# A change to a kernel

A Trainium2 kernel in raw Bass. Each change is traced through the code before it is run; then its result is given, and at the end why.

## The inputs

From the reference program:

~~~python
D_MODEL = 1024
BATCH = 1
SEQ = 512
DEPTH = 1
GRID_W = 64
CTX_LEN = 256
N_MIXERS = 2
N_A_LAYERS = (DEPTH + N_MIXERS - 1) // N_MIXERS
N_B_LAYERS = DEPTH // N_MIXERS
POOL_WINDOWS = (2, 4, 8, 16)
POOL_GROUPS = 4
POOL_GROUP_DIM = D_MODEL // POOL_GROUPS
NA_HEADS = 16
NA_HEAD_DIM = D_MODEL // NA_HEADS
WIN_H = 8
WIN_W = 16
COL_BAND = 2 * WIN_W
D_FF = 2816
CONV_W = 3
ADA_CHUNKS = 6
EPS = 1e-6
NEG_INF = -1e30
DEPTH_2 = 2
N_GDN_LAYERS = (DEPTH_2 + N_MIXERS - 1) // N_MIXERS
N_GLA_LAYERS = DEPTH_2 // N_MIXERS
CHUNK = 64
CONV_K = 4
GDN_HEADS = 8
GDN_DK = 128
GDN_DV = 256
GDN_KEY = GDN_HEADS * GDN_DK
GDN_VAL = GDN_HEADS * GDN_DV
GDN_QKV = 2 * GDN_KEY + GDN_VAL
GDN_IN = GDN_QKV + GDN_VAL + 2 * GDN_HEADS
GLA_HEADS = 4
GLA_DK = 128
GLA_DV = 256
GLA_KEY = GLA_HEADS * GLA_DK
GLA_VAL = GLA_HEADS * GLA_DV
GLA_RANK = 16
GLA_GATE_NORM = 16.0
GLA_IN = 2 * GLA_KEY + 2 * GLA_VAL + GLA_RANK
DEEP_ALPHA = (2.0 * DEPTH_2) ** 0.25
LN_EPS = 1e-5
RMS_EPS = 1e-6
def setup_inputs(seed=0):
    out = dict(first_inputs(seed))
    for name, value in second_inputs(seed + 1).items():
        if name != "x":
            out[name + "_2"] = value
    return out
def setup_inputs(seed=0):
    import zlib
    import numpy as np
    out = dict(_drawn_inputs(seed))
    spreads = {}
    factors = {'mix_pre_g': 3.259,
     'mix_post_g': 3.391,
     'ffn_pre_g': 2.707,
     'ffn_post_g': 3.387,
     'ffn_conv_b': 6.656,
     'gdn_norm_w_2': 8.0,
     'gla_b_gk_2': 6.773,
     'gla_norm_w_2': 8.0}
    for name, (base, spread) in spreads.items():
        noise = np.random.default_rng([zlib.crc32(name.encode()), seed]).standard_normal(out[name].shape)
        drawn = base * np.exp(spread * noise) if base else spread * noise
        out[name] = __import__('jax').numpy.asarray(drawn.astype(out[name].dtype))
    for name, factor in factors.items():
        out[name] = (out[name] * factor).astype(out[name].dtype)
    return out
~~~

## The kernel

This version passes the check below. Parts that the changes do not touch are left out, as marked.

~~~python
import concourse.bass as bass
from concourse import mybir
from concourse.alu_op_type import AluOpType as ALU
from contextlib import ExitStack
P = 128
T, D = 512, 1024
TT, KD = T // P, D // P
DFF = 2816
FC = DFF // P
POOL_GROUPS, POOL_WINDOWS = 4, (2, 4, 8, 16)
GDIM = D // POOL_GROUPS
BAND = P + 16
# ... lines 13 to 18 left out
EPS, LN_EPS = 1e-6, 1e-5
# ... lines 20 to 37 left out
NSCAL = 11
O_BANK = (6, 0, 2, 4)
GC, BSC, RK, RKI, KEG, KDS, VSC, GL, QA, QS, GLOG = range(NSCAL)
# ... lines 41 to 46 left out
def build(nc, a, out, debug=None):
# ... lines 48 to 70 left out
    scal = at("scal", CONST + 5920, [NSCAL, TT, H])
    stat = at("stat", CONST + 7328, [8, 8])
# ... lines 73 to 166 left out
    with ExitStack() as ctx:
        ps = ctx.enter_context(nc.psum_tensor("ps", [P, 8, 512], f32))
        made = {}
        def S(name):
            if name not in made:
                made[name] = ctx.enter_context(nc.semaphore(name))
            return made[name]
# ... lines 174 to 313 left out
        def _(pool):
# ... lines 315 to 343 left out
            nc.gpsimd.memset(tinv[:], 0.0).then_inc(S("tinv_zero"), 1)
            def mask_rows(i):
                pool.wait_ge(gc_read[i // 2], 16)
                nc.gpsimd.tensor_tensor(attn[:, i], attn[:, i], mask_add[:].unsqueeze(1).broadcast_to([P, H, P]), ALU.add)\
                    .then_inc(S("rows_masked"), 1)
            pool.wait_ge(S("gates_ready"), 1)
            mask_rows(0)
            mask_rows(1)
            low(U_GIN + 3, 0, wh[:, 1, :], wl[:, 1, :])
            mask_rows(2)
            mask_rows(3)
            low(U_GIN + 4, 1, wh[:, 0, :], wl[:, 0, :])
            with pool.Fori(U_GIN // 2 + 3, END_GOUT // 2) as i:
                low_pair(i, True)
            low(END_GOUT, 0, wh_gout[:], wl_end[:])
            low(U_LIN, 1, wh[:, 1, :], wl[:, 1, :])
            with pool.Fori(U_LIN // 2 + 1, UNITS // 2) as i:
                low_pair(i)
            pool.wait_ge(hi_done, UNITS)
            nc.gpsimd.tensor_tensor(wl_last[:], raw[:, (UNITS - 1) % 2, :], wh_last[:].bitcast(f32), ALU.subtract)\
                .then_inc(unit_split, 1)
        @block.scalar
        def _(act):
            def high(u, s, nth, w=None, used=None):
                act.wait_ge(raw_full[s], (nth + 1) * 16)
                if not (isinstance(u, int) and u < 2):
                    act.wait_ge(w_used, u - 1 if used is None else used)
                nc.scalar.activation(wh[:, s if w is None else w, :], raw[:, s, :], ACT.Copy).then_inc(hi_done, 1)
            def high_at(first, i, s, crossed=False):
                slot = (first + s) % 2
                high(first + s + i * 2, slot, i + (first + s) // 2, 1 - slot if crossed else slot)
            def high_end(u, hi):
                act.wait_ge(raw_full[u % 2], (u // 2 + 1) * 16)
                nc.scalar.activation(hi, raw[:, u % 2, :], ACT.Copy).then_inc(hi_done, 1)
                high(u + 1, (u + 1) % 2, (u + 1) // 2, w_slot(u + 1), u - 1)
            sums = [0]
            def scratch_free():
                if sums[0]:
                    act.wait_ge(S("squares_summed"), sums[0])
                sums[0] += 1
# ... lines 384 to 393 stand in the diff
                nc.scalar.activation(xth[:, :, tt * P:(tt + 1) * P],
                                     bank2(b).rearrange("p (k n) -> p k n", n=P), ACT.Copy).then_inc(S("parts_hi"), 1)
            def square_sum_about(tt):
                scratch_free()
                nc.scalar.activation(junk_ln[:], xres[:, tt, :], ACT.Square, bias=mv[:, tt, 0:1], accum_out=mv[:, tt, 1:2])\
                    .then_inc(S("squares_summed"), 1)
            def layer_norm_sums(first, split=None):
                for tt in range(TT):
                    act.wait_ge(S("ln_mean"), first + tt + 1)
                    square_sum_about(tt)
                    root(mv[:, tt, 1:2])
                    if split and tt >= 1:
                        split(tt - 1)
                if split:
                    split(TT - 1)
            def row(dst, src, name):
                act.dma_start(dst, src.partition_broadcast(P)).then_inc(S(name), 16)
            act.dma_start(rows[KD:KD + LH, 0, :], a["gla_b_gk_2"][0].rearrange("(k n) -> k n", n=P)).then_inc(S("rows_in"), 16)
            ada_cols = a["ada_b"][0].rearrange("(k n) -> k n", n=P)
            act.dma_start(rows[12:14, 0, :], a["gdn_norm_w_2"][0].rearrange("(k n) -> k n", n=P)).then_inc(S("rows_in"), 16)
            act.dma_start(rows[14:30, 0, :], ada_cols[0:2 * KD, :]).then_inc(S("rows_in"), 16)
            act.dma_start(rows[30:46, 0, :], ada_cols[3 * KD:5 * KD, :]).then_inc(S("rows_in"), 16)
            act.dma_start(rows[46:54, 0, :], a["mix_pre_g"][0].rearrange("(k n) -> k n", n=P)).then_inc(S("rows_in"), 16)
            act.dma_start(rows[54:62, 0, :], a["ffn_pre_g"][0].rearrange("(k n) -> k n", n=P)).then_inc(S("rows_in"), 16)
            cw = a["ffn_conv_w"][0].rearrange("j (k n) -> (j k) n", n=P)
            cb = a["ffn_conv_b"][0].rearrange("(k n) -> k n", n=P)
            nch = 2 * FC
            act.dma_start(rows[0:2 * nch, 1, :], cw[0:2 * nch, :]).then_inc(S("rows_in"), 16)
            act.dma_start(rows[0:nch, 2, :], cw[2 * nch:3 * nch, :]).then_inc(S("rows_in"), 16)
            act.dma_start(rows[nch:2 * nch, 2, :], cb).then_inc(S("rows_in"), 16)
            act.dma_start(rows[:, 3, :], a["gdn_conv_w_2"][0].rearrange("j (k n) -> (j k) n", n=P)).then_inc(S("rows_in"), 16)
            act.dma_start(vec_rows[0:1, :], a["pool_scale"]).then_inc(S("rows_in"), 16)
            act.dma_start(vec_rows[32:33, :], a["mix_post_g"]).then_inc(S("rows_in"), 16)
            act.dma_start(pool_band[:].rearrange("p g n -> p (g n)"), a["pool_band"]).then_inc(S("band_in"), 16)
            act.wait_ge(S("prepared"), 4)
            for half in range(2):
                c = 2 * D + half * 512
                act.dma_start(gate_bias[32 * half:32 * half + 1, 0:512], a["ada_b"][:, c:c + 512]).then_inc(S("post_in"), 16)
            act.wait_ge(S("rows_turned"), 1)
            nc.scalar.activation(c_col[:], ps[:, 6, 0:KD], ACT.Silu).then_inc(S("c_silu"), 1)
            for tt in range(TT):
                act.wait_ge(S("x_in"), 16 * TT)
                square_sum(junk[:], xres[:, tt, :], stat[:, 0, tt:tt + 1])
            root(stat[:, 0, 0:TT])
            act.wait_ge(S("inverse_done"), 1)
            for tt in range(TT):
                nc.scalar.activation(xn[:, tt, :], xres[:, tt, :], ACT.Copy, scale=stat[:, 0, tt:tt + 1]).then_inc(S("xn_done"), 1)
# ... lines 441 to 449 left out
            def norm_square(what, tt):
                act.wait_ge(S("y_mm") if what == "y" else S("x1_done"), tt + 1)
                square_sum(junk[:], bank2(mixed_bank(tt)) if what == "y" else xres[:, tt, :],
                           stat[:, 1 if what == "y" else 2, tt:tt + 1])
            def norm_root(what, tt):
                root(stat[:, 1 if what == "y" else 2, tt:tt + 1])
            def norm_scale(tt):
                act.wait_ge(S("inverse_done"), 2 + NORM_ORDER.index(("u", tt)))
                act.wait_ge(S("pool_mm"), POOL_GROUPS + KD)
                nc.scalar.activation(xn[:, tt, :], xres[:, tt, :], ACT.Copy, scale=stat[:, 2, tt:tt + 1]).then_inc(S("xn_done"), 1)
# ... lines 460 to 489 left out
            for k in range(0, KD, 2):
                nc.scalar.activation(pooled[:, k + 1, :], pooled[:, k + 1, :], ACT.Identity, scale=mod_cols[:, SC2, k + 1:k + 2],
                                     bias=mod_cols[:, SH2, k + 1:k + 2]).then_inc(S("pooled_written"), 1)
# ... lines 493 to 499 left out
            def conv_middle(i, s, sub):
# ... lines 501 to 507 left out
                nc.scalar.activation(conv_out[:, s, sub, :], ps[:, 2 * s + sub, :], ACT.Identity,
                                     scale=conv_taps[:, 0, ds(chunk + 2 * FC, 1)],
                                     bias=conv_taps[:, 1, ds(chunk + 2 * FC, 1)]).then_inc(S("conv_mid"), 1)
# ... lines 511 to 535 left out
                .then_inc(S("masks_in"), 16)
            with act.Fori(0, DOWN // 2 - 1) as i:
                for s in range(2):
                    high_at(U_DOWN + 2, i, s)
            high_end(END_DOWN, wh_down[:])
            for tt in range(TT):
                act.wait_ge(S("proj_mm"), tt + 1)
                square_sum(junk_f[:], bank2(2 * tt), stat[:, 3, tt:tt + 1])
                root(stat[:, 3, tt:tt + 1])
                if tt >= 1:
                    parts_high(0, tt - 1, 2 * (tt - 1))
            parts_high(0, TT - 1, 2 * (TT - 1))
            high(U_GIN + 1, (U_GIN + 1) % 2, (U_GIN + 1) // 2, w_slot(U_GIN + 1))
            act.wait_ge(S("x2_done"), TT)
            for tt in range(TT):
                act.dma_start(x_spill[tt * P:(tt + 1) * P, :], xres[:, tt, :]).then_inc(S("x_spilled"), 16)
            row(alog_dt[:, 0, :], a["gdn_a_log_2"][0], "alog_in")
            row(alog_dt[:, 1, :], a["gdn_dt_bias_2"][0], "alog_in")
            def high_gin(n):
                high(U_GIN + n, (U_GIN + n) % 2, (U_GIN + n) // 2, w_slot(U_GIN + n))
            def conv_first(n, sub):
                piece = 2 * n + sub
                if sub == 0:
                    act.wait_ge(S("qkv_half"), n + 1)
                else:
                    act.wait_ge(w_used, U_GIN + n + 1)
                if n >= 9:
                    act.wait_ge(S("v_turned"), 2 * (n - 8))
                act.wait_ge(S("conv_silu"), max(piece - 1, 0))
                act.wait_ge(S("cols_done"), 3)
                ch = (8, 0, 16)[min(n // 4, 2)] + 2 * (n % 4 if n < 8 else n - 8) + sub
                nc.scalar.activation(conv_v[:, sub, :], ps[:, piece_bank(piece), :], ACT.Copy,
                                     scale=gdn_taps[:, 3, ch:ch + 1]).then_inc(S("tap3"), 1)
            def silu(n, sub):
                act.wait_ge(S("qkv_conv"), 2 * n + sub + 1)
                dst = qkt[:, 1 - n // 4, 2 * (n % 4) + sub, :] if n < 8 else conv_v[:, sub, :]
                nc.scalar.activation(dst, conv_v[:, sub, :], ACT.Silu).then_inc(S("conv_silu"), 1)
            def square(n):
                act.wait_ge(S("conv_silu"), 2 * n + 2)
                nc.scalar.activation(squares[:, n], qkt[:, 1 - n // 4, 2 * (n % 4):2 * (n % 4) + 2, :], ACT.Square).then_inc(S("sq_done"), 1)
# ... lines 576 to 581 stand in the diff
                    dd = nc.scalar.activation(attn[:, i, h, :], attn[:, i, h, :], ACT.Exp, bias=scal[:, QA, i, h:h + 1])
                dd.then_inc(S("dec_exp"), 1)
            def prod_copy(i, level):
                act.wait_ge(S("p1_mm"), 4 * (i // 2) + i % 2 + 1 + (2 if level == 6 else 0))
                p1 = bank2(4 + 2 * (i % 2)).rearrange("p (h n) -> p h n", n=P)
                if level == 6:
                    nc.scalar.activation(prods[i % 2][64:128, :, 0:64], p1[64:128, :, 0:64], ACT.Copy).then_inc(S("prod_done"), 1)
                else:
                    nc.scalar.activation(prods[i % 2][:, :, 0:32], p1[:, :, 0:32], ACT.Copy).then_inc(S("prod_done"), 1)
            act.wait_ge(S("ba_mm"), 1)
            act.wait_ge(S("parts_lo"), 1 * TT)
            nc.scalar.activation(ba_cols[:], ps[:, 3, :], ACT.Copy).then_inc(S("ba_exp"), 1)
            conv_first(0, 0)
            act.wait_ge(S("ba_ready"), 1)
            nc.scalar.activation(ba_tmp[:, 0], ba_tmp[:, 0], ACT.Exp, scale=-1.0).then_inc(S("ba_exp"), 1)
            nc.scalar.activation(ba_tmp[:, 2], ba_tmp[:, 2], ACT.Exp).then_inc(S("ba_exp"), 1)
            act.wait_ge(S("ba_exp"), 3)
            nc.scalar.activation(ba_tmp[:, 2], ba_tmp[:, 2], ACT.Ln, bias=1.0).then_inc(S("ba_exp"), 1)
            act.wait_ge(S("alog_in"), 48)
            nc.scalar.activation(alog_dt[:, 0, :], alog_dt[:, 0, :], ACT.Exp).then_inc(S("ba_exp"), 1)
            silu(0, 0)
            act.wait_ge(S("gc_mm"), 1)
            nc.scalar.activation(gc_turned[0:TT * H, :], ps[0:TT * H, 7, 128:256], ACT.Copy).then_inc(S("gc_turned"), 1)
            act.wait_ge(S("gc_turned"), 1)
            act.dma_start(gc_rows, gc_turned[0:TT * H, :]).then_inc(S("gc_written"), 16)
            conv_first(0, 1)
            high_gin(2)
            act.wait_ge(S("gc_written"), 16)
            for half in range(2):
                q = slice(half * TT * H // 2, (half + 1) * TT * H // 2)
                act.dma_start(attn[:, 2 * half:2 * half + 2].rearrange("p t h c -> p (t h c)"),
                              gc_rows[q, :].rearrange("q c -> (q c)").partition_broadcast(P)).then_inc(gc_read[half], 16)
            silu(0, 1)
            conv_first(1, 0)
            silu(1, 0)
            act.wait_ge(S("gc_ready"), 1)
            nc.scalar.activation(scal[:, KEG], scal[:, GC], ACT.Exp).then_inc(S("gc_exp"), 1)
            nc.scalar.activation(scal[:, KDS], scal[:, KDS], ACT.Exp).then_inc(S("gc_exp"), 1)
            nc.scalar.activation(scal[:, GL], ps[:, 7, 96:128].rearrange("p (t h) -> p t h", h=H), ACT.Exp).then_inc(S("gc_exp"), 1)
            def second(n):
                conv_first(n, 1)
                high_gin(n + 2)
                silu(n, 1)
            def first(n):
                conv_first(n, 0)
                silu(n, 0)
            conv_first(1, 1)
            high_gin(3)
            silu(1, 1)
            conv_first(2, 0)
            decay(0)
            decay(1)
            conv_first(2, 1)
# ... lines 635 to 641 stand in the diff
            conv_first(3, 1)
            silu(3, 0)
            high_gin(5)
            silu(3, 1)
# ... lines 646 to 652 stand in the diff
                square(n)
            first(8)
            second(8)
            sums_copy(2)
            first(9)
            second(9)
            root(scal[:, QS].rearrange("p t h -> p (t h)"))
            first(10)
            second(10)
            conv_first(11, 0)
            silu(11, 0)
            for i in (0, 1):
                prod_copy(i, 5)
            second(11)
            conv_first(12, 0)
            for i in (0, 1):
                prod_copy(i, 6)
            silu(12, 0)
            second(12)
            conv_first(13, 0)
            silu(13, 0)
            for i in (2, 3):
                prod_copy(i, 5)
            second(13)
            conv_first(14, 0)
            for i in (2, 3):
                prod_copy(i, 6)
            silu(14, 0)
            second(14)
            conv_first(15, 0)
            silu(15, 0)
            def first_output(h):
                act.wait_ge(S("o_mm"), h + 1)
                square_sum(junk_o[:], ps[:, 4 + h % 2, 0:DV], coef[:, 0, 0, h:h + 1])
                act.wait_ge(S("kv_mm"), h + 1)
                nc.scalar.activation(val[:, 0, h, :], ps[:, 4 + h % 2, 0:DV], ACT.Copy).then_inc(S("o_copied"), 1)
            def first_state(h):
                act.wait_ge(S("kv_mm"), h + 1)
                nc.scalar.activation(state[:, h, :], ps[:, 6 + h % 2, 0:DV], ACT.Copy).then_inc(S("s_done"), 1)
            first_output(0)
            conv_first(15, 1)
# ... lines 694 to 701 left out
            def new_values(n):
                act.wait_ge(S("sv_mm"), n - H + 1)
                nc.scalar.activation(val[:, n // H, n % H, :], ps[:, 2 + n % 2, 0:DV], ACT.Copy, scale=scal[:, VSC, n // H, n % H:n % H + 1])\
# ... lines 705 to 720 left out
            root(coef[:, 1].rearrange("p t h -> p (t h)"))
# ... lines 722 to 776 left out
            for h in range(LH):
                act.wait_ge(S("gk_mm"), h + 1)
                nc.scalar.activation(zg[:, h, :], ps[:, 4 + h, :], ACT.Identity, bias=bgk_norm[:, h:h + 1]).then_inc(S("gk_z"), 1)
# ... lines 780 to 782 left out
            nc.scalar.activation(eg2[:], eg2[:], ACT.Ln, bias=1.0).then_inc(S("gk_exp"), 1)
# ... lines 784 to 814 left out
            def output_squares(tt):
                for h in range(LH):
                    act.wait_ge(S("lo_mm"), tt * LH + (h | 1) + 1)
                    square_sum(junk_g[:], ps[:, O_BANK[tt] + h // 2, (h % 2) * DV:(h % 2 + 1) * DV], stat[:, 4 + tt, h:h + 1])
                root(stat[:, 4 + tt, 0:LH])
# ... lines 820 to 832 left out
        def _(v):
# ... lines 834 to 838 left out
            roots = [0]
            def inv_root(x, total, eps, count):
                v.wait_ge(S("squares_summed"), count)
                V.tensor_scalar(x, x, 1.0 / total, eps, ALU.mult, ALU.add).then_inc(S("mean_done"), 1)
                inverse(x)
            def inverse(x):
                roots[0] += 1
                v.wait_ge(S("root_done"), roots[0])
# ... lines 847 to 874 left out
            def ada_sum(j):
# ... lines 876 to 878 left out
                if j == 2:
                    v.wait_ge(S("post_in"), 32)
                    V.tensor_tensor(ada_part[:, j % 2, :], ps[:, j % 2, :], gate_bias[:, 0:512], ALU.add).then_inc(S("ada_summed"), 1)
# ... lines 882 to 885 left out
            def mod_col(j, b, which, gain=None):
                v.wait_ge(S("mod_mm"), j + 1)
                out, bias = mod_cols[:, which, :], cond_cols[:, which, :]
                if gain is None:
                    V.tensor_tensor(out, ps[:, b, 0:KD], bias, ALU.add).then_inc(S("mods_done"), 1)
                else:
                    V.scalar_tensor_tensor(out, ps[:, b, 0:KD], 1.0, bias, ALU.add, ALU.add).then_inc(S("cols_done"), 1)
                    v.wait_ge(S("cols_done"), 9 if which == SC1 else 12)
                    V.tensor_tensor(out, out, cond_cols[:, gain, :], ALU.mult).then_inc(S("mods_done"), 1)
            def norm(what, tt):
                inv_root(stat[:, 1 if what == "y" else 2, tt:tt + 1], D, EPS, TT + NORM_ORDER.index((what, tt)) + 1)
            def add_mixed(tt):
                y = bank2(mixed_bank(tt))
                V.scalar_tensor_tensor(y, y, stat[:, 1, tt:tt + 1], g1_row[:], ALU.mult, ALU.mult).then_inc(S("scaled"), 1)
                own("scaled")
                V.tensor_tensor(xres[:, tt, :], xres[:, tt, :], y, ALU.add).then_inc(S("x1_done"), 1)
# ... lines 902 to 905 left out
            inv_root(stat[:, 0, 0:TT], D, EPS, TT)
# ... lines 907 to 920 left out
            for cb in range(KD):
# ... lines 922 to 924 left out
                V.scalar_tensor_tensor(pooled[:, cb, :], band_sum[:, cb // 2, :], mod_cols[:, SH1, cb:cb + 1], pooled[:, cb, :],
                                       ALU.mult, ALU.add).then_inc(S("pooled_ready"), 1)
# ... lines 927 to 952 left out
            def modulated(k):
                V.tensor_scalar(pooled[:, k, :], pooled[:, k, :], mod_cols[:, SC2, k:k + 1], mod_cols[:, SH2, k:k + 1],
                                ALU.mult, ALU.add).then_inc(S("pooled_ready"), 1)
# ... lines 956 to 962 left out
            def up_taps(i, s, sub):
# ... lines 964 to 966 left out
                V.scalar_tensor_tensor(dst[:, 1:T], src[:, 0:T - 1], conv_taps[:, 0, ds(chunk, 1)], dst[:, 1:T],
                                       ALU.mult, ALU.add).then_inc(S("conv_left"), 1)
                v.wait_ge(S("conv_left"), i * 4 + 2 * s + sub + 1)
                V.scalar_tensor_tensor(dst[:, 0:T - 1], src[:, 1:T], conv_taps[:, 1, ds(chunk, 1)], dst[:, 0:T - 1],
                                       ALU.mult, ALU.add).then_inc(S("conv_done"), 1)
# ... lines 972 to 991 left out
            def gate_sum(k):
# ... lines 993 to 999 left out
                V.scalar_tensor_tensor(g2_acc[:], ada[:, u % ADA_SLOTS, k % 2, :], c_col[:, k:k + 1], g2_acc[:], ALU.mult, ALU.add)\
# ... lines 1001 to 1019 left out
            up_taps(UP // 2 - 1, 0, 1)
            act_parts(0)
            act_parts(1)
            up_taps(UP // 2 - 1, 1, 0)
            up_taps(UP // 2 - 1, 1, 1)
            up_product(UP // 2 - 1, 0)
            up_product(UP // 2 - 1, 1)
            v.wait_ge(S("act_done"), 2 + FC)
            for u in range(2, DOWN):
                act_parts(u)
            v.wait_ge(S("masks_in"), 64)
            V.memset(ba_w[:, :, 2 * H:32], 0.0).then_inc(S("padded"), 1)
            for tt in range(TT):
                inv_root(stat[:, 3, tt:tt + 1], D, EPS, 3 * TT + tt + 1)
                V.scalar_tensor_tensor(f_scaled[:, tt, :], bank2(2 * tt), stat[:, 3, tt:tt + 1], g2_row[:],
                                       ALU.mult, ALU.mult).then_inc(S("scaled"), 1)
                own("scaled")
                V.tensor_tensor(xres[:, tt, :], xres[:, tt, :], f_scaled[:, tt, :], ALU.add).then_inc(S("x2_done"), 1)
                if tt >= 1:
                    parts_low(0, tt - 1, 2 * (tt - 1))
            parts_low(0, TT - 1, 2 * (TT - 1))
            def th(x):
                return x.rearrange("p (t h) -> p t h", h=H)
            def taps(n, sub):
                piece = 2 * n + sub
                src, dst = ps[:, piece_bank(piece), :], conv_v[:, sub, :]
                ch = (8, 0, 16)[min(n // 4, 2)] + 2 * (n % 4 if n < 8 else n - 8) + sub
                v.wait_ge(S("tap3"), piece + 1)
                for j in (1, 2, 3):
                    if j > 1:
                        v.wait_ge(S("tap_mid"), piece * 2 + j - 1)
                    V.scalar_tensor_tensor(dst[:, j:T], src[:, 0:T - j], gdn_taps[:, 3 - j, ch:ch + 1], dst[:, j:T], ALU.mult, ALU.add)\
                        .then_inc(S("qkv_conv") if j == 3 else S("tap_mid"), 1)
            count = [0]
            def step(ins):
                count[0] += 1
                ins.then_inc(S("vec_step"), 1)
                v.wait_ge(S("vec_step"), count[0])
            def key_diagonal(c):
                i, g = cell(c)
                v.wait_ge(S("kk_mm"), c + 1)
# ... lines 1061 to 1070 stand in the diff
                                ps[:, 6, :].rearrange("p (t c j) -> p t j c", c=4, j=32)[:, :, 0:2, :], EPS, None, ALU.add)\
                    .then_inc(S("mean_done"), 1)
            def key_factors(half):
                roots[0] += 1
                v.wait_ge(S("root_done"), roots[0])
                hs = slice(4 * half, 4 * half + 4)
                step(V.reciprocal(scal[:, RK, :, hs], scal[:, RKI, :, hs]))
                step(V.tensor_tensor(scal[:, VSC, :, hs], ba_tmp[:, 0, :, hs], scal[:, RK, :, hs], ALU.mult))
                step(V.scalar_tensor_tensor(scal[:, BSC, :, hs], scal[:, VSC, :, hs], -1.0, scal[:, RK, :, hs], ALU.mult, ALU.mult))
                step(V.tensor_tensor(scal[:, KDS, :, hs], scal[:, KDS, :, hs], scal[:, RK, :, hs], ALU.mult))
            def negated(c):
                i, g = cell(c)
                v.wait_ge(S("kk_mm"), c + 1)
                v.wait_ge(S("dec_exp"), i + 1)
                for h in range(4 * g, 4 * g + 4):
                    nn = V.scalar_tensor_tensor(neg[:, i, h, :], ps[:, keys_bank(c), (h % 4) * P:(h % 4 + 1) * P],
                                                scal[:, BSC, i, h:h + 1], attn[:, i, h, :], ALU.mult, ALU.mult)
                nn.then_inc(S("neg_done"), 1)
            def substitute(first, last):
                for j in range(first, last - 1, -1):
                    n = 31 - j
                    prod = outer[:, 0:j * n].rearrange("p (r c) -> p r c", c=n)
                    done = 2 * (30 - j) + 1
                    v.wait_ge(S("diag_done"), done)
                    V.tensor_tensor(prod, diag[:, 0:j, j:j + 1].broadcast_to([P, j, n]), diag[:, j:j + 1, j + 1:32].broadcast_to([P, j, n]),
                                    ALU.mult).then_inc(S("diag_done"), 1)
                    v.wait_ge(S("diag_done"), done + 1)
                    V.tensor_tensor(diag[:, 0:j, j + 1:32], diag[:, 0:j, j + 1:32], prod, ALU.add).then_inc(S("diag_done"), 1)
            def attention(c):
                i, g = cell(c)
                v.wait_ge(S("kq_mm"), c + 1)
                for h in range(4 * g, 4 * g + 4):
                    at_ = V.scalar_tensor_tensor(attn[:, i, h, :], ps[:, cell_bank(16 + c), (h % 4) * P:(h % 4 + 1) * P],
                                                 scal[:, RK, i, h:h + 1], attn[:, i, h, :], ALU.mult, ALU.mult)
                at_.then_inc(S("attn_done"), 1)
            def values(h, half):
                v.wait_ge(S("v_turned"), 2 * h + half + 1)
                if h == 0:
                    v.wait_ge(S("ss_mm"), 1)
                V.tensor_tensor(val[:, 2 * half:2 * half + 2, h, :], ps[:, 3, :].rearrange("p (t n) -> p t n", n=DV),
                                scal[:, RKI, 2 * half:2 * half + 2, h:h + 1].broadcast_to([P, 2, DV]), ALU.mult).then_inc(S("val_done"), 1)
# ... lines 1112 to 1119 left out
                    v.wait_ge(S("p1_mm"), 4)
                V.transpose(turned_inv[0:32, i % 2, :, 0:32], tinv[0:32, i, :, 0:32])
                V.transpose(turned_inv[64:96, i % 2, :, 0:32], tinv[64:96, i, :, 64:96]).then_inc(S("yt_done"), 1)
            def turned_6(i):
                y = bank2(4 + 2 * (i % 2)).rearrange("p (h n) -> p h n", n=P)
                V.transpose(turned_inv[32:64, i % 2, :, 0:32], y[0:32, :, 32:64])
                V.transpose(turned_inv[32:64, i % 2, :, 32:64], tinv[32:64, i, :, 32:64]).then_inc(S("yt_done"), 1)
            def level_6(i):
                v.wait_ge(S("yy_mm"), 4 * (i // 2) + i % 2 + 3)
                y = bank2(4 + 2 * (i % 2)).rearrange("p (h n) -> p h n", n=P)
                V.tensor_copy(tinv[0:64, i, :, 64:128], y[0:64, :, 64:128]).then_inc(S("y_done"), 1)
            def keys_decayed(i):
                v.wait_ge(S("ktok_mm"), i + 1)
                V.tensor_tensor(kdec[:, i], bank2(4 + 2 * (i % 2)).rearrange("p (h n) -> p h n", n=P),
                                scal[:, KDS, i, :].unsqueeze(2).broadcast_to([P, H, P]), ALU.mult).then_inc(S("kdec_done"), 1)
            def solved_first(h, n):
                v.wait_ge(S("u_mm"), h + n)
                b, c = first_home(h)
                V.tensor_tensor(val[:, 0, h:h + n, :], ps[:, b, c.start:c.start + n * DV].rearrange("p (h n) -> p h n", n=DV),
                                scal[:, VSC, 0, h:h + n].unsqueeze(2).broadcast_to([P, n, DV]), ALU.mult).then_inc(S("u_done"), 1)
            v.wait_ge(S("masks_in"), 64)
            V.tensor_scalar(mask_add[:], tri[:], -1.0, 1e30, ALU.add, ALU.mult).then_inc(S("gates_ready"), 1)
            ba = ps[:, 6, 64:128].rearrange("p (t n) -> p t n", n=2 * H)
            v.wait_ge(S("ba_turned"), 1)
            v.wait_ge(S("alog_in"), 48)
            step(V.tensor_tensor(ba_tmp[:, 1], ba[:, :, H:2 * H], alog_dt[:, 1, :].unsqueeze(1).broadcast_to([P, TT, H]), ALU.add))
            step(V.tensor_copy(ba_tmp[:, 0], ba[:, :, 0:H]))
            V.scalar_tensor_tensor(ba_tmp[:, 2], ba_tmp[:, 1], -1.0, ba_tmp[:, 1], ALU.mult, ALU.min).then_inc(S("ba_ready"), 1)
            taps(0, 0)
            v.wait_ge(S("ba_exp"), 5)
            step(V.tensor_scalar(ba_tmp[:, 0], ba_tmp[:, 0], 1.0, None, ALU.add))
            step(V.scalar_tensor_tensor(ba_tmp[:, 3], ba_tmp[:, 1], 0.0, ba_tmp[:, 2], ALU.max, ALU.add))
            V.reciprocal(ba_tmp[:, 0], ba_tmp[:, 0]).then_inc(S("gates_ready"), 1)
            V.scalar_tensor_tensor(scal[:, GLOG], ba_tmp[:, 3], -1.0, alog_dt[:, 0, :].unsqueeze(1).broadcast_to([P, TT, H]),
                                   ALU.mult, ALU.mult).then_inc(S("glog_done"), 1)
            taps(0, 1)
            v.wait_ge(S("gc_mm"), 1)
            step(V.tensor_copy(scal[:, GC], th(ps[:, 7, 64:96])))
            step(V.tensor_scalar(scal[:, QA], scal[:, GC], -1.0, None, ALU.mult))
            V.tensor_tensor(scal[:, KDS], th(ps[:, 7, 96:128]), scal[:, GC], ALU.subtract).then_inc(S("gc_ready"), 1)
            taps(1, 0)
# ... lines 1161 to 1172 stand in the diff
            key_factors(0)
            negated(0)
            negated(1)
            taps(3, 1)
            negated(2)
            negated(3)
            taps(4, 0)
            key_diagonal(4)
            key_diagonal(5)
# ... lines 1182 to 1188 stand in the diff
                negated(c)
            taps(5, 1)
            taps(6, 0)
            v.wait_ge(S("diag_read"), 16)
            V.memset(diag[:].rearrange("p r c -> p (r c)")[:, 0:1024:33], 1.0).then_inc(S("diag_done"), 1)
            substitute(30, 22)
            taps(6, 1)
            substitute(21, 18)
            taps(7, 0)
            substitute(17, 14)
            taps(7, 1)
            attention(0)
            substitute(13, 12)
            taps(8, 0)
            substitute(11, 10)
            taps(8, 1)
            attention(1)
            attention(2)
            values(0, 0)
            values(0, 1)
            taps(9, 0)
            substitute(9, 8)
            taps(9, 1)
            query_sums()
            attention(3)
            attention(4)
            values(1, 0)
            substitute(7, 6)
            values(1, 1)
            taps(10, 0)
            substitute(5, 1)
            attention(5)
            roots[0] += 1
            v.wait_ge(S("root_done"), roots[0])
            step(V.reciprocal(scal[:, QA], scal[:, QS]))
            step(V.tensor_scalar(scal[:, QS], scal[:, QA], KEY_SCALE, None, ALU.mult))
            step(V.scalar_tensor_tensor(scal[:, QA], scal[:, QA], KEY_SCALE * KEY_SCALE / DV, scal[:, QA], ALU.mult, ALU.mult))
            taps(10, 1)
            attention(6)
            attention(7)
            values(2, 0)
# ... lines 1230 to 1271 left out
            def new_state(i, h):
# ... lines 1273 to 1277 left out
                else:
                    V.scalar_tensor_tensor(state[:, h, :], state[:, h, :], scal[:, GL, i, h:h + 1], kv, ALU.mult, ALU.add)\
                        .then_inc(S("s_done"), 1)
            def join_outputs(i, h):
                n = i * H + h
                v.wait_ge(S("o_copied"), n + 1)
                V.scalar_tensor_tensor(val[:, i, h, :], ps[:, 4 + n % 2, 0:DV], scal[:, KEG, i, h:h + 1], val[:, i, h, :], ALU.mult, ALU.add)\
                    .then_inc(S("o_joined"), 1)
            def rest_of(i, h):
                m = (i - 1) * H + h
                v.wait_ge(S("ks_mm"), m + 1)
                V.scalar_tensor_tensor(val[:, i, h, :], ps[:, m % 2, 0:DV], scal[:, KEG, i, h:h + 1], val[:, i, h, :],
# ... lines 1290 to 1309 left out
            step(V.tensor_tensor(coef[:, 1], coef[:, 0], scal[:, QA], ALU.mult))
            V.tensor_scalar(coef[:, 1], coef[:, 1], EPS, None, ALU.add).then_inc(S("mean_done"), 1)
            roots[0] += 1
            v.wait_ge(S("root_done"), roots[0])
            step(V.reciprocal(coef[:, 2], coef[:, 1]))
            V.tensor_tensor(coef[:, 3], coef[:, 2], scal[:, QS], ALU.mult).then_inc(S("coef_done"), 1)
# ... lines 1316 to 1323 left out
            def layer_norm(stage, name, summed, banks, split=None, halved=None):
                def residual(tt):
                    v.wait_ge(S("proj_mm"), stage * TT + tt + 1)
                    V.scalar_tensor_tensor(xres[:, tt, :], xres[:, tt, :], ALPHA, bank2(banks[tt]), ALU.mult, ALU.add,
# ... lines 1328 to 1330 left out
                def residual_halves(tt):
                    for half in range(2):
                        c = slice(half * 512, half * 512 + 512)
                        v.wait_ge(S("proj_mm"), stage * TT + tt + 1 + half)
                        V.scalar_tensor_tensor(xres[:, tt, c], xres[:, tt, c], ALPHA, ps[:, banks[tt] + half, :], ALU.mult, ALU.add,
# ... lines 1336 to 1338 left out
                    V.tensor_scalar(mv[:, tt, 0:1], mv[:, TT, 0:1], mv[:, TT, 1:2], -1.0 / D, ALU.add, ALU.mult).then_inc(S("ln_mean"), 1)
                def mean(tt):
                    V.tensor_scalar(mv[:, tt, 0:1], mv[:, tt, 0:1], -1.0 / D, None, ALU.mult).then_inc(S("ln_mean"), 1)
                def centre(tt):
                    own("ln_mean")
                    V.scalar_tensor_tensor(centred[:, tt % 2, :], xres[:, tt, :], mv[:, tt, 0:1], ln_gb[:, 0, :],
                                           ALU.add, ALU.mult).then_inc(S("ln_step"), 1)
                    v.wait_ge(S("squares_summed"), summed + tt + 1)
                    V.tensor_scalar(mv[:, tt, 1:2], mv[:, tt, 1:2], 1.0 / D, LN_EPS, ALU.mult, ALU.add).then_inc(S("mean_done"), 1)
                def scale(tt):
                    inverse(mv[:, tt, 1:2])
                    own("ln_step")
                    for c in (slice(0, 512), slice(512, D)) if tt == halved else (slice(0, D),):
                        V.scalar_tensor_tensor(xres[:, tt, c], centred[:, tt % 2, c], mv[:, tt, 1:2], ln_gb[:, 1, c],
                                               ALU.mult, ALU.add).then_inc(S(name + "_done"), 1)
# ... lines 1354 to 1367 left out
            step(V.memset(attn_g[:], 1.0))
            step(V.memset(attn_g[:].rearrange("p h (t c) -> p h t c", c=P)[:, :, :, 0:1], 0.0))
# ... lines 1370 to 1372 left out
            step(V.scalar_tensor_tensor(eg2[:], zg[:], 0.0, eg2[:], ALU.min, ALU.subtract))
            v.wait_ge(unit_split, U_LIN + 4)
            step(V.tensor_tensor_scan(bg[:].rearrange(flat), attn_g[:].rearrange(flat), eg2[:].rearrange(flat), 0.0, ALU.mult, ALU.add))
            step(V.memset(attn_g[:], 0.0))
# ... lines 1377 to 1425 left out
            for tt in range(TT - 1):
                for h in range(LH):
# ... lines 1428 to 1432 left out
                    else:
                        v.wait_ge(S("st_done"), n - LH + 1)
                        V.scalar_tensor_tensor(states[:, tt, h, :], states[:, tt - 1, h, :], glast_exp[:, h, tt:tt + 1], kv,
                                               ALU.mult, ALU.add).then_inc(S("st_done"), 1)
            gate_weight_pair(TT - 1)
            def output_gate(tt):
                inv_root(stat[:, 4 + tt, 0:LH], DV, EPS, 5 * TT + TT * H + (tt + 1) * LH)
                v.wait_ge(S("lgate_done"), LIN_GATE // 2 + TT)
                for h in range(LH):
                    og = V.scalar_tensor_tensor(gg[:, tt, h, :], ps[:, O_BANK[tt] + h // 2, (h % 2) * DV:(h % 2 + 1) * DV],
                                                stat[:, 4 + tt, h:h + 1], gg[:, tt, h, :], ALU.mult, ALU.mult)
# ... lines 1444 to 1453 left out
        def _(pe):
# ... lines 1455 to 1724 left out
            def chunk(n, sub, *between, end=()):
# ... lines 1726 to 1731 left out
                mm = col_chunk(w_slot(U_GIN + n), sub, ps[:, piece_bank(piece), :],
                               lambda k: [step() for at_k, step in between if at_k == k])
                mm.then_inc(S("qkv_half") if sub == 0 else w_used, 1)
                for step in end:
                    step()
# ... lines 1737 to 1747 left out
            def turn_query_sums():
                pe.wait_ge(S("sums_copied"), 1)
                for tt in range(TT):
                    mm = turn(ps[:, 6, tok(tt)], sum_rows[:, tok(tt)])
                mm.then_inc(S("ss_mm"), 1)
            def keys_keys(c):
                i, g = cell(c)
                if c == 0:
                    pe.wait_ge(S("gc_exp"), 3)
                elif c >= 4:
                    pe.wait_ge(S("neg_done"), c - 3)
                pe.wait_ge(S("conv_silu"), 4 * g + 4)
                for h in range(4 * g, 4 * g + 4):
                    mm = X.matmul(ps[:, keys_bank(c), (h % 4) * P:(h % 4 + 1) * P], qkt[:, 1, h, tok(i)], qkt[:, 1, h, tok(i)],
                                  start=True, stop=True)
                mm.then_inc(S("kk_mm"), 1)
            def keys_queries(c):
                i, g = cell(c)
                if c < 3:
                    pe.wait_ge(S("neg_done"), c + 6)
                else:
                    pe.wait_ge(S("attn_done"), c - 2)
                pe.wait_ge(S("conv_silu"), 4 * g + 12)
                for h in range(4 * g, 4 * g + 4):
                    mm = X.matmul(ps[:, cell_bank(16 + c), (h % 4) * P:(h % 4 + 1) * P], qkt[:, 1, h, tok(i)], qkt[:, 0, h, tok(i)],
                                  start=True, stop=True)
                mm.then_inc(S("kq_mm"), 1)
            def turn_values(h, half):
                pe.wait_ge(S("conv_silu"), 16 + 2 * h + 2)
                if h or half:
                    pe.wait_ge(S("val_done"), 2 * h + half)
                for tt in (2 * half, 2 * half + 1):
                    for sub in range(2):
                        o = (tt % 2) * DV + sub * P
                        mm = turn(ps[:, 3, o:o + P], conv_v[:, sub, tok(tt)])
                mm.then_inc(S("v_turned"), 1)
            def head2(b, h):
                return ps[:, b + h // 4, (h % 4) * P:(h % 4 + 1) * P]
            def level_first(i, level):
                if level == 5:
                    if i == 0:
                        pe.wait_ge(S("attn_done"), 8)
                    elif i == 1:
                        pe.wait_ge(S("mean_done"), 1 + 2 * TT + TT + 3)
                        pe.wait_ge(S("gc_exp"), 3)
                    else:
                        pe.wait_ge(S("kdec_done"), i - 1)
                n = 4 * (i // 2) + i % 2 + (3 if level == 6 else 1)
                pe.wait_ge(S("yt_done"), n)
                for h in range(H):
                    o = head2(4 + 2 * (i % 2), h)
                    if level == 6:
                        mm = X.matmul(o[64:128, 0:64], neg[0:64, i, h, 64:128], turned_inv[0:64, i % 2, h, 0:64], start=True, stop=True)
                    else:
                        for r in (slice(0, 64), slice(64, 128)):
                            k = slice(r.start, r.start + 32)
                            mm = X.matmul(o[r, 0:32], neg[k, i, h, r], turned_inv[k, i % 2, h, 0:32], start=True, stop=True)
                mm.then_inc(S("p1_mm"), 1)
            def level_second(i, level):
                n = 4 * (i // 2) + i % 2 + (3 if level == 6 else 1)
                pe.wait_ge(S("prod_done"), n)
                for h in range(H):
                    o = head2(4 + 2 * (i % 2), h)
                    if level == 6:
                        mm = X.matmul(o[0:64, 64:128], prods[i % 2][64:128, h, 0:64], tinv[64:128, i, h, 64:128], start=True, stop=True)
                    else:
                        for r in (slice(0, 64), slice(64, 128)):
                            m, n = slice(r.start, r.start + 32), slice(r.start + 32, r.stop)
                            mm = X.matmul(o[m, n], prods[i % 2][r, h, 0:32], tinv[r, i, h, n], start=True, stop=True)
                mm.then_inc(S("yy_mm"), 1)
            def turn_keys_of(i):
                pe.wait_ge(S("y_done"), 4 * (i // 2) + i % 2 + 3)
                for h in range(H):
                    mm = turn(head2(4 + 2 * (i % 2), h), qkt[:, 1, h, tok(i)])
                mm.then_inc(S("ktok_mm"), 1)
            def solve_first(h):
                b, c = first_home(h)
                pe.wait_ge(S("val_done"), 2 * h + 1 if h < H - 1 else 2 * H)
                pe.wait_ge(S("y_done"), 8)
                if 4 <= h < H - 1:
                    pe.wait_ge(S("kdec_done"), 3)
                X.matmul(ps[:, b, c], tinv[:, 0, h, :], val[:, 0, h, :], start=True, stop=True).then_inc(S("u_mm"), 1)
            def do(f, *args):
                return lambda: f(*args)
            def both(f, i, *level):
                return lambda: (f(i, *level), f(i + 1, *level))
            def outputs(i, h):
                n = i * H + h
# ... lines 1836 to 1856 left out
            glog = scal[:, GLOG].rearrange("p t h -> p (t h)")
# ... lines 1858 to 2117 left out
~~~

## The check

Each version is built for the chip and then run in the instruction-level simulator with its race detector on. The run must end, and the outputs must be finite and agree with the reference within bounds. A version can fail by a data race, a semaphore race, a deadlock, NaN or inf, wrong values, a read of memory that it has not written, or a refusal by the build. The simulator fills memory that was never written with NaN and refuses most reads of bytes that still belong to an earlier tile.

## Change 1, to the kernel above

~~~diff
--- before.py
+++ after.py
@@ -384,10 +384,10 @@
             def square_sum(scratch, x, total):
                 scratch_free()
                 nc.scalar.activation(scratch, x, ACT.Square, accum_out=total).then_inc(S("squares_summed"), 1)
-            roots = [0]
+            means = [0]
             def root(x):
-                roots[0] += 1
-                act.wait_ge(S("mean_done"), roots[0])
+                means[0] += 1
+                act.wait_ge(S("mean_done"), means[0])
                 nc.scalar.activation(x, x, ACT.Sqrt).then_inc(S("root_done"), 1)
             def parts_high(stage, tt, b):
                 act.wait_ge(S("turned"), (stage + 1) * TT + tt + 1)
@@ -576,6 +576,10 @@
             def sums_copy(n):
                 act.wait_ge(S("ss_mm"), 1)
                 nc.scalar.activation(sum_rows[:], ps[:, 6, :], ACT.Copy).then_inc(S("sums_copied"), 1)
+            def key_root(half):
+                act.wait_ge(S("keys_summed"), 4 * half + 4)
+                sums = scal[:, RKI, :, 4 * half:4 * half + 4]
+                nc.scalar.activation(sums, sums, ACT.Sqrt, bias=stat[:, 0, 7:8]).then_inc(S("root_done"), 1)
             def decay(i):
                 act.wait_ge(S("rows_masked"), i + 1)
                 for h in range(H):
@@ -635,7 +639,7 @@
             high_gin(4)
             silu(2, 0)
             silu(2, 1)
-            root(scal[:, RKI, :, 0:4])
+            key_root(0)
             conv_first(3, 0)
             decay(2)
             decay(3)
@@ -646,7 +650,7 @@
             first(4)
             second(4)
             square(4)
-            root(scal[:, RKI, :, 4:8])
+            key_root(1)
             for n in range(5, 8):
                 first(n)
                 second(n)
@@ -1061,10 +1065,8 @@
                 for h in range(4 * g, 4 * g + 4):
                     dd = V.scalar_tensor_tensor(junk_d[:, h % 4], ps[:, keys_bank(c), (h % 4) * P:(h % 4 + 1) * P], 1.0, ident[:],
                                                 ALU.mult, ALU.mult, accum_out=scal[:, RKI, i, h:h + 1])
-                step(dd)
-            def key_sums(half):
-                V.tensor_scalar(scal[:, RKI, :, 4 * half:4 * half + 4], scal[:, RKI, :, 4 * half:4 * half + 4], EPS, None, ALU.add)\
-                    .then_inc(S("mean_done"), 1)
+                dd.then_inc(S("keys_summed"), 1)
+                v.wait_ge(S("keys_summed"), c + 1)
             def query_sums():
                 v.wait_ge(S("ss_mm"), 2)
                 V.tensor_scalar(scal[:, QS].rearrange("p t (j c) -> p t j c", c=4),
@@ -1161,12 +1163,12 @@
             v.wait_ge(S("gates_ready"), 1)
             taps(1, 1)
             taps(2, 0)
+            V.memset(stat[:, 0, 7:8], EPS)
             key_diagonal(0)
             key_diagonal(1)
             taps(2, 1)
             key_diagonal(2)
             key_diagonal(3)
-            key_sums(0)
             taps(3, 0)
             v.wait_ge(S("gc_exp"), 3)
             v.wait_ge(S("gates_ready"), 2)
@@ -1182,7 +1184,6 @@
             taps(4, 1)
             key_diagonal(6)
             key_diagonal(7)
-            key_sums(1)
             taps(5, 0)
             key_factors(1)
             for c in range(4, 8):
~~~

### Trace

1. The diff, in order.
 - Hunk 1: in the scalar block, the counter list `roots` becomes `means`. `root(x)` still waits on `mean_done` and still increments `root_done`.
 - Hunk 2: new `key_root(half)`. It waits on `keys_summed`, runs Sqrt in place on `scal[:, RKI, :, 4*half:4*half+4]` with bias `stat[:, 0, 7:8]`, and increments `root_done`.
 - Hunks 3 and 4: the two `root(scal[:, RKI, ...])` calls become `key_root(0)` and `key_root(1)`.
 - Hunk 5: `key_diagonal` now increments `keys_summed` and waits for `c + 1` instead of `step(dd)`. `key_sums`, which added EPS and incremented `mean_done`, is removed.
 - Hunk 6: adds `V.memset(stat[:, 0, 7:8], EPS)` and drops `key_sums(0)`.
 - Hunk 7: drops `key_sums(1)`.

2. Scalar side count of `mean_done`, with TT = 4. `root(stat[:, 0, 0:TT])` takes 1. `norm_root` over "y" and "u" takes 2*4 = 8, reaching 9. The four `root(stat[:, 3, tt:tt + 1])` calls reach 13. In the old code the two key roots waited for 14 and 15, and the QS root waited for 16. In the new code `key_root` does not touch `means`, so `root(scal[:, QS]...)` waits for 14. The vector side gives 13 from `inv_root`, none from the keys, and one from `query_sums`, which is 14. The scalar wait for QS is therefore met by exactly the right increment.

3. Vector side count of `root_done`. `key_factors` still does `roots[0] += 1` and waits on `root_done`. The scalar engine gives 13, then `key_root(0)` makes 14, `key_root(1)` makes 15 and QS makes 16. The vector waits are 14 in `key_factors(0)`, 15 in `key_factors(1)` and 16 before `V.reciprocal(scal[:, QA], scal[:, QS])`. All of these agree. The vector block's own `roots` list is declared separately and is untouched by the rename.

4. Is any name `roots` still used in the scalar block? The printed scalar lines use it only inside `root`, which was renamed throughout. The ranges left out cannot be read, but the printed ones leave nothing dangling.

5. Does `key_root` read complete sums? `key_diagonal(c)` for c = 0..3 leaves `keys_summed` at 4, and `key_root(0)` waits for 4*0 + 4 = 4. With c = 4..7 it reaches 8, and `key_root(1)` waits for 8. Both sides follow the same half split that `cell(c)` gave before. The increment sits on the last of four instructions on the vector queue, which the Trainium skill's PSUM page lists as strict FIFO, and it fires when that engine instruction completes. Diagonals 4..7 write heads 4:8, while `key_root(0)` writes heads 0:4, so they are disjoint.

6. Does removing `step(dd)` break the `vec_step` numbering? `step` counts inside the list `count`, which is incremented together with the semaphore, and no wait with a literal on `vec_step` is printed. The later numbers shift down on both sides alike. The replacement `v.wait_ge(S("keys_summed"), c + 1)` still holds the queue until the diagonal completes, so the reuse of `junk_d` by the next cell stays ordered.

7. The new operand `stat[:, 0, 7:8]`. The `stat` tile is [8, 8] per partition, and the printed uses of row 0 are columns 0:TT, so column 7 is free there. It is a [P, 1] pointer bias, which ACTIVATE accepts. It is written by the memset before `key_diagonal(0)`. The first reader waits for `keys_summed` at 4, after four diagonals, each of which the vector engine itself waited for. The memset precedes them on the strict FIFO queue, and it lies well ahead, beyond `taps(2, 1)`. The value is Sqrt(sum + EPS), as before. No stale read follows.

8. The key sum later read by `values` is `scal[:, RKI]`, holding the Sqrt result, and `key_factors` takes its reciprocal. Sqrt now includes the EPS through the bias, so the values match.

9. Which other waits relied on the removed `mean_done` increments? On the tensor queue, `level_first(i, level)` has, for level 5 and i == 1:
 `pe.wait_ge(S("mean_done"), 1 + 2 * TT + TT + 3)`.
 With TT = 4 this is 1 + 8 + 4 + 3 = 16. The literal 3 stood for `key_sums(0)`, `key_sums(1)` and `query_sums()`. The diff does not touch this line.

10. What value does `mean_done` hold when the tensor engine arrives? By step 2 it is 14 after `query_sums`, since 13 come from norms and one from queries. Two more increments are needed. Which is the next producer? In the printed vector program it is `V.tensor_scalar(coef[:, 1], coef[:, 1], EPS, None, ALU.add)`, giving 15, and after it the layer norm's `mean_done` in `centre`, giving 16.

11. Can those be reached without `level_first(1, 5)`? The coefficient step needs output squares for every head. `first_output(h)` on the scalar engine waits for `o_mm`, and it comes after `prod_copy(1, 5)` in scalar order. `prod_copy(1, 5)` waits for `p1_mm` >= 4*0 + 1 + 1 = 2. `p1_mm` is incremented only at the end of `level_first`, at level 5 once for i = 0 and once for i = 1. With the tensor queue stopped before the matmuls of i = 1, `p1_mm` stays at 1. So the scalar queue stops at `prod_copy(1, 5)`.

12. The vector queue follows. `join_outputs` waits for `o_copied`, which comes from that stopped scalar queue, and `level_6` waits for `yy_mm` from the stopped tensor queue. The coefficient step sits behind them in program order. So `mean_done` remains 14, and the three engines wait on one another.

13. Could an omitted line supply the two increments? The passing code's own scalar count put the QS root at 16 with a matching literal of 16 in `level_first`, so the total before that point was exactly 16. Two producers were removed and none added. Some call sites of `level_first` are left out, but `prod_copy(1, 5)` in the printed code needs the i = 1 call.

14. Remaining places: `gc_exp`, `rows_masked` and `dec_exp` are unchanged. The memset writes SBUF in fp32 and its operand is legal. Nothing printed suggests a refusal by the build or an earlier race.

15. Weighing. The arithmetic change itself is sound, and its private counters agree. The stale threshold of 16 on the tensor queue against a reachable 14 is certain on every schedule, since no timing can supply the missing increments. The forecast is that the run stops with PE waiting on `mean_done` in `level_first(1, 5)`, ACT on `p1_mm`, and DVE behind them.

Verdict before the run: it deadlocks (chance of passing: 3 in 100).

### Result

The version deadlocked.

~~~text
DeadlockException: Deadlock detected!
simulate(): machine quiescent with 22 timeline(s) still parked — deadlock:
  core 0 I-1199: parked on SemWait { wait: SyncWait { sync_type: semaphore, id: 182, ant_name: Some("p1_mm"), wait_mode: sem_ge_imm, wait_value: Some(2), wait_reg: None }, receive_overhead_ns: 8 }
  core 0 I-3025: parked on SemWait { wait: SyncWait { sync_type: semaphore, id: 168, ant_name: Some("tap3"), wait_mode: sem_ge_imm, wait_value: Some(24), wait_reg: None }, receive_overhead_ns: 7 }
  core 0 I-305: parked on SemWait { wait: SyncWait { sync_type: semaphore, id: 103, ant_name: Some("unit_split"), wait_mode: sem_ge_imm, wait_value: Some(47), wait_reg: None }, receive_overhead_ns: 0 }
[cut]
~~~

## Trying a fix

Step 9 names the fault: the untouched wait for `mean_done` at 16 in `level_first(1, 5)`, where 14 is reachable. I-1199, parked on `p1_mm` at 2, is its `prod_copy(1, 5)`; the other printed waits fit queues behind it. The threshold has to end at `query_sums`.

~~~diff
--- before.py
+++ after.py
@@ -1790,5 +1790,5 @@
                         pe.wait_ge(S("attn_done"), 8)
                     elif i == 1:
-                        pe.wait_ge(S("mean_done"), 1 + 2 * TT + TT + 3)
+                        pe.wait_ge(S("mean_done"), 1 + 2 * TT + TT + 1)
                         pe.wait_ge(S("gc_exp"), 3)
                     else:
~~~

The wait becomes 1 + 8 + 4 + 1 = 14, the increment of `query_sums`, so bank 6 is still read before the matmuls of `i == 1` overwrite it. The counts of `root_done` and `keys_summed` already agree. What remains is a wait on `mean_done` or another use of `stat` column 7 in a left-out line, or a late race that the deadlock hid. A pass is likely. Chance of passing: 88 in 100.

The patched version passed the check.

Only this threshold differs, so the pass confirms that 14 can be met and that the wait for 16, which the printed part of the message does not show, held up the run. By the printed order of the vector queue the fourteenth increment is that of `query_sums`, so bank 6 is read before `level_first(1, 5)` overwrites it. The patch cures the fault, adds no order and gives up no part of the change. The run showed none of the risks that the forecast named in left-out lines, though it does not show those lines themselves; the patched version was not run on a chip.

## Why change 1 failed

The deciding rule comes from the code: a threshold must not exceed the increments that can arrive without that wait having passed. Before the change the two `key_sums` calls and `query_sums` supplied exactly the 3 in the tensor queue's sum, so the wait was met just after the vector engine's read of bank 6. A chip would hang too, since the printed code leaves no other increment that could arrive and the Trainium skill's page on debugging hangs lists unsatisfiable semaphore waits as a cause.

The trace in hindsight. The forecast of a deadlock was right. Steps 9 and 10 decided it, and they hold.

Step 12 names `join_outputs` and `level_6` for the vector queue; the message fits an earlier first stop, at the wait for `tap3` in `taps(11, 1)`. Its conclusion that the engines wait on one another stands.

Step 2 rests on left-out call sites of `norm_root`, step 5 on the left-out `cell(c)`, and step 13 on left-out call sites of `level_first`. The pass with a threshold of 14 bears out the count of step 2. The patched version keeps the new bias column and `keys_summed`, so the check finds no fault in what steps 5 to 8 accepted.

To carry over. When a change removes increments of a shared counting semaphore, search every engine's program for waits on that semaphore and recompute each against the increments that can still arrive without that wait having passed. Matching the counters of the two engines being edited is not enough.
